# A change to a kernel

A Trainium2 kernel in raw Bass. Each change is traced through the code before it is run; then its result is given, and at the end why.

## The inputs

From the reference program:

~~~python
D_MODEL = 1024
BATCH = 1
SEQ = 256
DEPTH = 2
MEM_LEN = 256
HEAD_DIM = 64
POOL_WINDOWS = (2, 4, 8, 16)
POOL_WIDTH = D_MODEL // 4
POOL_GROUP = POOL_WIDTH // len(POOL_WINDOWS)
DSA_HEADS = 8
DSA_WIDTH = DSA_HEADS * HEAD_DIM
DSA_PATTERNS = ((128, 1), (512, 4), (2048, 16))
DSA_BLOCK = 128
MEM_HEADS = 4
MEM_WIDTH = MEM_HEADS * HEAD_DIM
MIX_WIDTH = POOL_WIDTH + DSA_WIDTH + MEM_WIDTH
IN_WIDTH = POOL_WIDTH + 3 * DSA_WIDTH + MEM_WIDTH
SPLITS = (POOL_WIDTH, POOL_WIDTH + DSA_WIDTH, POOL_WIDTH + 2 * DSA_WIDTH, POOL_WIDTH + 3 * DSA_WIDTH)
ROPE_THETA = 500000.0
ROT_DIM = HEAD_DIM // 4
N_EXPERTS = 64
TOP_K = 8
N_GROUPS = 8
TOPK_GROUPS = 4
D_EXPERT = 256
D_SHARED = 256
ROUTED_SCALE = 2.5
MOE_BLOCK = 128
LN_EPS = 1e-5
DEEPNORM_ALPHA = (2 * DEPTH) ** 0.25
DEEPNORM_BETA = (8 * DEPTH) ** -0.25
kernel_name = "hybrid_pool_dilated_mem_moe_deepnorm"
F32 = jnp.float32
_drawn_inputs = setup_inputs
def setup_inputs(seed: int = 0) -> dict:
    key = jax.random.key(seed)
    ks = jax.random.split(key, 20)
    nrm = lambda k, shape, scale: jax.random.normal(k, shape, F32) * scale
    L, D, E = DEPTH, D_MODEL, N_EXPERTS
    return {
        "x": nrm(ks[0], (BATCH, SEQ, D), 1.0),
        "mem": nrm(ks[1], (BATCH, MEM_LEN, D), 1.0),
        "w_in": nrm(ks[2], (L, D, IN_WIDTH), D ** -0.5),
        "w_pool": nrm(ks[3], (L, len(POOL_WINDOWS), POOL_GROUP, POOL_GROUP), POOL_GROUP ** -0.5),
        "pool_scale": 1.0 + nrm(ks[4], (L, POOL_WIDTH), 0.1),
        "w_mem_kv": nrm(ks[5], (L, D, 2 * MEM_WIDTH), D ** -0.5),
        "w_out": nrm(ks[6], (L, MIX_WIDTH, D), MIX_WIDTH ** -0.5 * DEEPNORM_BETA),
        "ln1_g": 1.0 + nrm(ks[7], (L, D), 0.02),
        "ln1_b": nrm(ks[8], (L, D), 0.02),
        "w_router": nrm(ks[9], (L, D, E), D ** -0.5),
        "router_bias": nrm(ks[10], (L, E), 0.01),
        "w_gate": nrm(ks[11], (L, E, D, D_EXPERT), D ** -0.5),
        "w_up": nrm(ks[12], (L, E, D, D_EXPERT), D ** -0.5),
        "w_down": nrm(ks[13], (L, E, D_EXPERT, D), D_EXPERT ** -0.5 * DEEPNORM_BETA),
        "ws_gate": nrm(ks[14], (L, D, D_SHARED), D ** -0.5),
        "ws_up": nrm(ks[15], (L, D, D_SHARED), D ** -0.5),
        "ws_down": nrm(ks[16], (L, D_SHARED, D), D_SHARED ** -0.5 * DEEPNORM_BETA),
        "ln2_g": 1.0 + nrm(ks[17], (L, D), 0.02),
        "ln2_b": nrm(ks[18], (L, D), 0.02),
    }
def setup_inputs(seed=0):
    import zlib
    import numpy as np
    out = dict(_drawn_inputs(seed))
    spreads = {}
    factors = {}
    for name, (base, spread) in spreads.items():
        noise = np.random.default_rng([zlib.crc32(name.encode()), seed]).standard_normal(out[name].shape)
        drawn = base * np.exp(spread * noise) if base else spread * noise
        out[name] = __import__('jax').numpy.asarray(drawn.astype(out[name].dtype))
    for name, factor in factors.items():
        out[name] = (out[name] * factor).astype(out[name].dtype)
    return out
~~~

## The kernel

This version passes the check below. Parts that the changes do not touch are left out, as marked.

~~~python
from contextlib import ExitStack
import numpy as np
import concourse.bass as bass
from concourse import mybir
F32 = mybir.dt.float32
BF16 = mybir.dt.bfloat16
I32 = mybir.dt.int32
ALU = mybir.AluOpType
ACT = mybir.ActivationFunctionType
AX = mybir.AxisListType
P = 128
DEPTH, D, S = 2, 1024, 256
NT = S // P
KD = D // P
HD = 64
DSA_HEADS, MEM_HEADS = 8, 4
SCALE = HD ** -0.5
WINDOWS = (2, 4, 8, 16)
PATTERNS = ((128, 1), (512, 4), (2048, 16))
ROT = HD // 4
POOL_W = D // 4
E, TOPK, GROUPS, TOP_GROUPS = 64, 8, 8, 4
F = 256
KF = F // P
SLOTS = 32
PAIRS = E // 2
SMALL_W = KD * E + E + 2 * HD + 2
SCRATCH = 9920
BLOCKS = PAIRS // 2
USES = [len(range(g, PAIRS, 3)) for g in range(3)]
ROUNDS = P // SLOTS
ROUTED_SCALE = 2.5
ALPHA = float((2 * DEPTH) ** 0.25)
EPS = 1e-5
BIG = 1e30
GONE = -3e38
CONSTS = {}
# ... lines 38 to 42 left out
NCONST = _at
def constants():
    c = np.zeros((P, NCONST), np.float32)
    def put(name, v):
        c[:, CONSTS[name][0]:CONSTS[name][1]] = v
# ... lines 48 to 52 left out
    half = ROT // 2
# ... lines 54 to 56 left out
    for h in range(0, P, HD):
        for d in range(ROT):
            cos[h + d] = np.cos(ang[:, d % half])
            sin[h + d] = np.sin(ang[:, d % half]) * (-1 if d < half else 1)
    put("cos", cos)
    put("sin", sin)
# ... lines 63 to 77 left out
ROTATE = list(range(32))
ROTATE[0:ROT] = [d + ROT // 2 for d in range(ROT // 2)] + list(range(ROT // 2))
HEAD_PAIRS = (DSA_HEADS + MEM_HEADS) // 2
DSA_PAIRS = DSA_HEADS // 2
def layer_fills(l):
# ... lines 83 to 86 left out
    for c in range(HEAD_PAIRS):
        f += [(f"s{2 * c}", 4), (f"s{2 * c + 1}", 5)]
        f += {0: [("u", 2)], 1: [("qm", 3)], 2: [("pooled", 2)], 3: [("pmix", 3)],
              4: [("wo0", 2), ("wo1", 3)]}.get(c, [])
        f += [(f"pT{2 * c}", 6), (f"pT{2 * c + 1}", 7), (f"o{c}", c % 2 if c < 4 else 0)]
    f += [("wo2", 1), ("xTb0", 6), ("xTb1", 7), ("wo3", 4), ("logit0", 0), ("sh0", 2), ("xTb2", 6), ("xTb3", 7)]
    f += [("logit1", 1), ("sh1", 3), ("cum", 0), ("shT", 6)]
    return f + [(f"acc{i}", i) for i in range(4)]
BANK_OF, ORDER = {}, {}
# ... lines 96 to 101 left out
CHUNKS = ["kv", "q", "k", "v", "uqm", "wo0", "wo1", "sgu", "sd"]
LAST_USE = ["vm", "raw1", "raw3", "v1", "qm", "wo2", "wo3", "sh1", "acc3"]
W_CHUNK = KD * 512
def build(nc, x, xt, memt, dense, shared_dn, small_w, ln1_g, ln1_b, w_gu, w_dn, ln2_g, ln2_b,
          consts, before_ones, pool_mat, out):
    with ExitStack() as ctx:
        def sb(name, shape, dt=F32):
            return ctx.enter_context(nc.sbuf_tensor(name, shape, dt))
        def sem(name):
            return ctx.enter_context(nc.semaphore(name))
        bank = [ctx.enter_context(nc.psum_tensor(f"bank{i}", [P, 512], F32)) for i in range(8)]
        acc = bank[0:4]
        G, H, Y = bank[4], bank[5], bank[6:8]
        slots = sb("slots", [P, 3, 3 * W_CHUNK])
        xs = sb("xs", [P, NT, D])
        xT = sb("xT", [P, KD, S])
        cst = sb("cst", [P, NCONST])
        r8 = sb("r8", [P, 2048])
        small = sb("small", [P, 76])
        identb = sb("identb", [P, P], BF16)
        bo = sb("bo", [P, P])
        sw = sb("sw", [P, SMALL_W])
        power = sb("power", [P, 1])
        scratch = sb("scratch", [P, SCRATCH])
        off = [0]
        def part(n, dt=F32):
            v = scratch[:, off[0]:off[0] + n]
            off[0] += n
            assert off[0] <= SCRATCH, off[0]
            return v if dt == F32 else v.bitcast(dt)
        qkT = part(8 * S).rearrange("p (c s) -> p c s", s=S)
        vv = part(NT * 512).rearrange("p (t n) -> p t n", t=NT)
        qmT = part(2 * S).rearrange("p (c s) -> p c s", s=S)
        kmT = part(2 * S).rearrange("p (c s) -> p c s", s=S)
        mixT = part(KD * S).rearrange("p (c s) -> p c s", s=S)
        vm = part(2 * S).rearrange("p (t n) -> p t n", t=2)
        uu = part(NT * 256).rearrange("p (t n) -> p t n", t=NT)
        pooledT = uu.rearrange("p t n -> p (t n)").rearrange("p (c s) -> p c s", s=S)
        raw = part(2 * 512).rearrange("p (b n) -> p b n", b=2)
        off[0] -= 2 * 512
        probs = [part(2 * 3 * P).rearrange("p (h n) -> p h n", h=2) for _ in range(2)]
        probs += [qkT[:, 4 * c:4 * c + 4, :].rearrange("p (h c) s -> p h (c s)", h=2) for c in range(2)]
        pT = part(2 * 512).rearrange("p (h n) -> p h n", h=2)
        rt = pT[:, 0, :]
        memT = [mixT, xT[:]]
        def prob_of(c):
            return probs[c % 2] if c < DSA_PAIRS else probs[2 + c - DSA_PAIRS]
        off[0] = 0
        xsp = part(NT * 3 * D // 2, BF16).rearrange("p (t s d) -> p t s d", t=NT, s=3)
        xres = part(NT * D).rearrange("p (t d) -> p t d", t=NT)
        yres = xres[:, 0, :]
        off[0] -= D
        xg_odd = part(KD * 2 * P)
        ysp = part(3 * D // 2, BF16).rearrange("p (s d) -> p s d", s=3)
        hh = part(2 * F).rearrange("p (t n) -> p t n", t=NT)
        hT = part(2 * F)
        sg = part(2 * F).rearrange("p (t n) -> p t n", t=NT)
        sel = part(2 * NT * P // 2, BF16).rearrange("p (b t c) -> p b t c", b=2, t=NT)
        selT = part(2 * P // 2, BF16).rearrange("p (b s) -> p b s", b=2)
        pos = part(NT * E)
        w3 = part(NT * E * 3 // 2, BF16).rearrange("p (t e s) -> p t e s", t=NT, s=3)
        off[0] = NT * 3 * D // 2 + D + KD * 2 * P
        sig = part(NT * E)
        biased = part(NT * E)
        masked = part(NT * E)
        chosen = part(NT * E)
        wts = part(NT * E)
        wres = part(NT * E)
        chosenb = part(NT * E // 2, BF16)
        g8 = part(NT * GROUPS * 8)
        gs = part(NT * GROUPS)
        cmp1 = part(GROUPS * GROUPS)
        cmp2 = part(GROUPS * GROUPS)
        rank = part(NT * GROUPS)
        gneg = part(NT * GROUPS)
        top = part(NT * 8)
        assert off[0] <= NT * 3 * D // 2 + D + KD * 2 * P + 3 * D // 2
        counts_i = sb("counts_i", [P, 1], I32)
        xg = [v.rearrange("p (k r e s) -> p k r e s", k=KD, r=2, e=2)
              for v in (xT[:].rearrange("p k s -> p (k s)"), xg_odd)]
        GU = [slots[:, i, 0:2 * W_CHUNK].rearrange("p (e j k n) -> p e j k n", e=2, j=2, k=KD) for i in range(3)]
        DN = [slots[:, i, 2 * W_CHUNK:].rearrange("p (e k n) -> p e k n", e=2, k=KF) for i in range(3)]
        region = [slots[:, 2, i * W_CHUNK:(i + 1) * W_CHUNK] for i in range(3)]
        W = [r.rearrange("p (k n) -> p k n", k=KD) for r in region]
        wr = sw[:, 0:KD * E].rearrange("p (k e) -> p k e", k=KD)
        rb = sw[:, KD * E:KD * E + E]
# ... lines 188 to 191 left out
        def cc(name):
            return cst[:, CONSTS[name][0]:CONSTS[name][1]]
# ... lines 194 to 204 left out
        wrec = small[:, 64:66]
        wslot = small[:, 66:68]
        cntf = small[:, 68:69]
        unread = small[:, 69:70]
# ... lines 209 to 233 left out
        split_hi = sem("split_hi")
        split_rs = sem("split_rs")
        split_rd = sem("split_rd")
# ... lines 237 to 239 left out
        class Pass:
            def __init__(self, tag):
# ... lines 242 to 244 left out
                self.selT_ps = sem(f"{tag}_selT_ps")
                self.selT_sb = sem(f"{tag}_selT_sb")
                self.h_full = sem(f"{tag}_h_full")
                self.silu_rd = sem(f"{tag}_silu_rd")
                self.h_rd = sem(f"{tag}_h_rd")
                self.hT_ps = sem(f"{tag}_hT_ps")
                self.hT_sb = sem(f"{tag}_hT_sb")
                self.y_full = sem(f"{tag}_y_full")
                self.hi_rd = sem(f"{tag}_hi_rd")
                self.res_rd = sem(f"{tag}_res_rd")
                self.mid_rd = sem(f"{tag}_mid_rd")
                self.lo_rd = sem(f"{tag}_lo_rd")
                self.comb = sem(f"{tag}_comb")
                self.w_in = [[sem(f"{tag}_{w}_in{b}") for b in range(3)] for w in ("gu", "dn")]
                self.pos_rd = sem(f"{tag}_pos_rd")
        main = Pass("main")
        more = [Pass(f"more{l}") for l in range(DEPTH)]
        block = ctx.enter_context(nc.Block())
        def stand_alone(eng):
            eng.sem_inc(carried, 1)
        def x_at(l, i, t):
            return x_ready, 4 * l + 2 * i + t + 2
        def x_before(l):
            return x_ready, 4 * l + 1
        def full_at(l, name):
            return full[BANK_OF[name]], ORDER[l, name] + 1
        def read_at(l, name):
            return read[BANK_OF[name]], ORDER[l, name] + 2
        def free_at(l, name):
            return read[BANK_OF[name]], ORDER[l, name] + 1
        def pairs_of_pass(base, body, start=0, ahead=None):
            for q in range(start, PAIRS):
                body(base + q, q, q % 3, q % 2, q // 3, q == 0, q == PAIRS - 1)
                if q == PAIRS // 2 and ahead is not None:
                    ahead()
        count_in = {}
        def load_count(eng, l):
            eng.wait_ge(route_rd, l + 1)
            stand_alone(eng)
            count_in[eng.engine, l] = eng.value_load(counts_i[0:1, 0:1], min_val=0, max_val=S)
        def place(eng, name):
            return f"{name}_{eng.engine}".replace(".", "_")
        def body_of(eng, name):
            return nc.body(place(eng, name), valid_engines=[eng.engine])
        def rounds(eng, l, run):
            eng.wait_ge(main.comb, l * PAIRS + PAIRS)
            stand_alone(eng)
            with eng.Fori(0, ROUNDS - 1) as r:
                run(more[l], l, r, r)
        def more_rounds(eng, run):
            eng.br(place(eng, "on"))
            for l in range(DEPTH):
                with body_of(eng, f"more{l}"):
                    rounds(eng, l, run)
                    eng.br(place(eng, f"on{l}"))
        def begin(eng, l, within):
            within.enter_context(body_of(eng, f"on{l - 1}" if l else "on"))
        def branch(eng, l, within):
            eng.br_lt(count_in[eng.engine, l], SLOTS + 1, on_true=place(eng, f"on{l}"), on_false=place(eng, f"more{l}"))
            within.close()
            if l == DEPTH - 1:
                nc.switch_bb(place(eng, f"on{l}"))
        @block.sync
        def _(sp):
            def chunk(l, c):
                r = c % 3
                if c >= 3:
                    sp.wait_ge(*full_at(l, LAST_USE[c - 3]))
                name = CHUNKS[c]
                if name == "sd":
                    sp.dma_start(region[r][:, 0:KF * D], shared_dn[l]).then_inc(chunk_in[r][0], 16)
                    sp.sem_inc(chunk_in[r][1], 16)
                else:
                    for h in range(2):
                        a, z = h * W_CHUNK // 2, (h + 1) * W_CHUNK // 2
                        sp.dma_start(region[r][:, a:z], dense[l, c][:, a:z]).then_inc(chunk_in[r][h], 16)
            def load_gu(ps, l, q, g):
                sp.dma_start(slots[:, g, 0:2 * W_CHUNK], w_gu[l * PAIRS + q]).then_inc(ps.w_in[0][g], 16)
            def load_dn(ps, l, q, g):
                sp.dma_start(slots[:, g, 2 * W_CHUNK:], w_dn[l * PAIRS + q]).then_inc(ps.w_in[1][g], 16)
            def norms(l, g_, b_):
                sp.dma_start(lng, g_.rearrange("l (o d) -> l o d", o=1)[l].to_broadcast([P, D])).then_inc(ln_in, 16)
                sp.dma_start(lnb, b_.rearrange("l (o d) -> l o d", o=1)[l].to_broadcast([P, D])).then_inc(ln_in, 16)
            def run(ps, l, turn, round_):
                base = turn * PAIRS
                if round_ is not None:
                    for q in range(3):
                        load_gu(ps, l, q, q)
                        load_dn(ps, l, q, q)
                def body(n, q, g, b, use, first, last):
                    sp.wait_ge(ps.h_full, n - 2)
                    load_gu(ps, l, q, g)
                    sp.wait_ge(ps.y_full, 2 * (n - 2))
                    load_dn(ps, l, q, g)
                pairs_of_pass(base, body, 3, (lambda: load_count(sp, l)) if round_ is None else None)
                if round_ is not None:
                    sp.wait_ge(ps.comb, base + PAIRS)
                    stand_alone(sp)
# ... lines 343 to 399 left out
        def _(pe):
            def fill(l, name):
                pe.wait_ge(*free_at(l, name))
                return bank[BANK_OF[name]]
            def filled(l, name, ins):
                ins.then_inc(full[BANK_OF[name]], 1)
            def chunk_wait(l, c, halves=(0, 1)):
                for h in halves:
                    pe.wait_ge(chunk_in[c % 3][h], 48 * l + 16 * (c // 3) + 16)
            def gather(ps, B, quarter, buf, to=G):
                for kk in range(2):
                    k = 2 * quarter + kk
                    for t in range(NT):
                        for s in range(3):
                            m = pe.matmul(to[:].rearrange("p (k x t c) -> p k x t c", k=2, x=4, t=NT)[:, kk, :, t, :],
                                          xsp[:, t, s, k::KD], sel[:, buf, t, :].rearrange("p (x c) -> p x c", x=4),
                                          start=s == 0, stop=s == 2)
                m.then_inc(ps.g_full, 1)
            def turn_sel(ps, q):
                if ps is not main:
                    stand_alone(pe)
                gb = G[:].bitcast(BF16)
                half = sel[:, q // 2 % 2, :, 64 * (q % 2):64 * (q % 2) + 64]
                for t in range(NT):
                    pe.transpose(gb[64 * t:64 * t + 64, 0:P], half[:, t, :], identb[:])
                for t in range(NT):
                    wq = w3[:, t].rearrange("p (r e) s -> p r (e s)", e=2)
                    m = pe.matmul(G[64 * t:64 * t + 64, 256:262], half[:, t, :], wq[:, q, :],
                                  start=True, stop=True)
                m.then_inc(ps.selT_ps, 1)
            def combine(ps, n, b):
                pe.wait_ge(ps.lo_rd, 2 * n + 2)
                for half in range(2):
                    for s in range(3):
                        for t in range(NT):
                            m = pe.matmul(acc[2 * t + half][:, :], selT[64 * t:64 * t + 64, b, :],
                                          ysp[64 * t:64 * t + 64, s, half * 512:(half + 1) * 512],
                                          start=False, stop=False, skip_group_check=True)
                m.then_inc(ps.comb, 1)
            def shared_turn(l):
                o = fill(l, "shT")
                for t in range(NT):
                    pe.wait_ge(*read_at(l, f"sh{t}"))
                    for kc in range(KF):
                        m = pe.transpose(o[:, (2 * t + kc) * P:(2 * t + kc + 1) * P], hh[:, t, kc::KF], ident)
                filled(l, "shT", m)
            def shared_down(l):
                pe.wait_ge(*read_at(l, "shT"))
                chunk_wait(l, 8)
                wd = region[2][:, 0:KF * D].rearrange("p (k n) -> p k n", k=KF)
                for t in range(NT):
                    for half in range(2):
                        name = f"acc{2 * t + half}"
                        o = fill(l, name)
                        for kc in range(KF):
                            m = pe.matmul(o[:, :], hT[:, (2 * t + kc) * P:(2 * t + kc + 1) * P],
                                          wd[:, kc, half * 512:(half + 1) * 512],
                                          start=kc == 0, stop=kc == KF - 1, skip_group_check=True)
                        filled(l, name, m)
            def run(ps, l, turn, round_):
                base = turn * PAIRS
                first_block = turn * BLOCKS
                first_fill = turn * 4 * BLOCKS
                pe.wait_ge(ps.sel_rd, first_block + 1)
                for f in range(4):
                    gather(ps, first_block, f, 0, bank[4 + f])
                pe.wait_ge(ps.g_sb, first_fill + 1)
                if round_ is None:
                    pe.wait_ge(w3_rd, l + 1)
                turn_sel(ps, 0)
                def body(n, q, g, b, use, first, last):
                    B, j = q // 2, q % 2
                    filling = B + 1 < BLOCKS
                    fills = first_fill + 4 * B + 4 + 2 * j
                    if j == 0:
                        pe.wait_ge(ps.g_sb, first_fill + 4 * B + 4)
                    pe.wait_ge(ps.w_in[0][g], (turn * USES[g] + use) * 16 + 16)
                    if not first:
                        pe.wait_ge(ps.hT_sb, n)
                    for k in range(KD):
                        for a in range(2):
                            m = pe.matmul(H[64 * a:64 * a + 64, :], xg[B % 2][:, k, j, a, :],
                                          GU[g][:, a, :, k, :], start=k == 0, stop=k == KD - 1)
                    m.then_inc(ps.h_full, 1)
                    if filling:
                        if j == 0:
                            pe.wait_ge(ps.sel_rd, first_block + B + 2)
                        pe.wait_ge(ps.selT_sb, n + 1)
                        gather(ps, first_block + B + 1, 2 * j, (B + 1) % 2)
                    if not first:
                        combine(ps, n - 1, 1 - b)
                    pe.wait_ge(ps.h_rd, n + 1)
                    for kc in range(KF):
                        m = pe.transpose(H[:, kc * P:(kc + 1) * P], hh[:, 0, kc::KF], ident)
                    m.then_inc(ps.hT_ps, 1)
                    if filling:
                        pe.wait_ge(ps.g_sb, fills + 1)
                        gather(ps, first_block + B + 1, 2 * j + 1, (B + 1) % 2)
                    pe.wait_ge(ps.w_in[1][g], (turn * USES[g] + use) * 16 + 16)
                    pe.wait_ge(ps.hT_sb, n + 1)
                    for half in range(2):
                        if not first:
                            pe.wait_ge(ps.res_rd, 2 * n - 1 + half)
                        for kc in range(KF):
                            for t in range(NT):
                                for a in range(2):
                                    r0 = 64 * t + 32 * a
                                    m = pe.matmul(Y[half][r0:r0 + 32, :], hT[:, kc * P + 64 * a + 32 * t:kc * P + 64 * a + 32 * t + 32],
                                                  DN[g][:, a, kc, half * 512:(half + 1) * 512],
                                                  start=kc == 0, stop=kc == KF - 1)
                        m.then_inc(ps.y_full, 1)
                    if not last:
                        if filling:
                            pe.wait_ge(ps.g_sb, fills + 2)
                        else:
                            pe.wait_ge(ps.selT_sb, n + 1)
                        turn_sel(ps, q + 1)
                pairs_of_pass(base, body, 0, (lambda: load_count(pe, l)) if round_ is None else None)
                combine(ps, base + PAIRS - 1, 1)
            within = ExitStack()
            more_rounds(pe, run)
            for l in range(DEPTH):
# ... lines 522 to 560 left out
                def values(t):
                    if t == 0:
                        chunk_wait(l, 3)
                    o = fill(l, f"v{t}")
                    for k in range(KD):
                        m = pe.matmul(o[:, :], xT[:, k, t * P:(t + 1) * P], W[0][:, k, :],
                                      start=k == 0, stop=k == KD - 1)
                    filled(l, f"v{t}", m)
                def pool_inputs(t):
                    if t == 0:
                        chunk_wait(l, 4)
                        fill(l, "u")
                    o = bank[BANK_OF["u"]]
                    for k in range(KD):
                        m = pe.matmul(o[:, t * 256:(t + 1) * 256], xT[:, k, t * P:(t + 1) * P], W[1][:, k, 0:256],
                                      start=k == 0, stop=k == KD - 1)
                    if t == NT - 1:
                        filled(l, "u", m)
                def memory_queries(j):
                    if j == 0:
                        fill(l, "qm")
                    o = bank[BANK_OF["qm"]]
                    for k in range(KD):
                        m = pe.matmul(o[:, j * S:(j + 1) * S], W[1][:, k, 256 + j * P:256 + (j + 1) * P], xT[:, k, :],
                                      start=k == 0, stop=k == KD - 1)
                    if j == 1:
                        filled(l, "qm", m)
                def pool_tokens():
                    pe.wait_ge(*read_at(l, "u"))
                    pe.wait_ge(pool_in, 16 * l + 16)
                    o = fill(l, "pooled")
                    for g in range(4):
                        h0 = 64 * (g % 2)
                        for t in range(NT):
                            m = pe.matmul(o[h0:h0 + 64, (g // 2) * S:(g // 2 + 1) * S], uu[:, t, 64 * g:64 * g + 64],
                                          pool_sb[:, t, g, :], start=t == 0, stop=t == NT - 1)
                    filled(l, "pooled", m)
                def pool_channels():
                    pe.wait_ge(*read_at(l, "pooled"))
                    pe.wait_ge(small_in, 16 * l + 16)
                    o = fill(l, "pmix")
                    for g in range(4):
                        h0 = 64 * (g % 2)
                        m = pe.matmul(o[h0:h0 + 64, (g // 2) * S:(g // 2 + 1) * S], wp[h0:h0 + 64, g // 2, :],
                                      pooledT[h0:h0 + 64, g // 2, :], start=True, stop=True)
                    filled(l, "pmix", m)
                begun = set()
                def project(i, ks):
# ... lines 609 to 614 left out
                    for k in ks:
                        pe.wait_ge(*read_at(l, "pmix" if k < 2 else f"o{k - 2}"))
                        first = not any(j == i for j, _ in begun)
                        begun.add((i, k))
# ... lines 619 to 640 left out
                def turn_probs(c):
                    src = (0, 1, 2) if c < DSA_PAIRS else (0, 2, 1, 3)
                    for h in range(2):
                        u = 2 * c + h
                        o = fill(l, f"pT{u}")
                        pe.wait_ge(p_rd, 2 * HEAD_PAIRS * l + u + 1)
                        for j, s_ in enumerate(src):
                            m = pe.transpose(o[:, j * P:(j + 1) * P], prob_of(c)[:, h, s_ * P:(s_ + 1) * P], ident)
                        filled(l, f"pT{u}", m)
# ... lines 650 to 712 left out
                def turn_tile(t):
                    pe.wait_ge(*x_at(l, 0, t))
                    for j in range(2):
                        name = f"xTb{2 * t + j}"
                        o = fill(l, name)
                        for kk in range(4):
                            m = pe.transpose(o[:, kk * P:(kk + 1) * P], xs[:, t, 4 * j + kk::KD], ident)
                        filled(l, name, m)
                def router(t):
                    for j in range(2):
                        pe.wait_ge(*read_at(l, f"xTb{2 * t + j}"))
                    o = fill(l, f"logit{t}")
                    for k in range(KD):
                        m = pe.matmul(o[:, 0:E], xT[:, k, t * P:(t + 1) * P], wr[:, k, :],
                                      start=k == 0, stop=k == KD - 1)
                    filled(l, f"logit{t}", m)
                def shared_up(t, ks):
                    if ks[0] == 0:
                        fill(l, f"sh{t}")
                    o = bank[BANK_OF[f"sh{t}"]]
                    for k in ks:
                        m = pe.matmul(o[:, :], xT[:, k, t * P:(t + 1) * P], W[1][:, k, :],
                                      start=k == 0, stop=k == KD - 1)
                    if ks[-1] == KD - 1:
                        filled(l, f"sh{t}", m)
# ... lines 738 to 761 left out
        def _(act):
            def copy(out_, in_, **kw):
                return act.activation(out_, in_, ACT.Copy, **kw)
            def take(l, name):
                act.wait_ge(*full_at(l, name))
                return bank[BANK_OF[name]]
            def evac(l, name, dst):
                copy(dst, take(l, name)[:, :]).then_inc(read[BANK_OF[name]], 1)
            def run(ps, l, turn, round_):
                base = turn * PAIRS
                first_fill = turn * 4 * BLOCKS
                def g_quarter(B, quarter, src=G):
                    act.wait_ge(ps.g_full, first_fill + 4 * B + quarter + 1)
                    dst = xg[B % 2][:, 2 * quarter:2 * quarter + 2].rearrange("p k r e s -> p (k r e s)")
                    copy(dst, src[:, :]).then_inc(ps.g_sb, 1)
                for f in range(4):
                    g_quarter(0, f, bank[4 + f])
                def body(n, q, g, b, use, first, last):
                    act.wait_ge(ps.h_full, n + 1)
                    act.activation(sg[:, 0, :], H[:, 0:F], ACT.Silu).then_inc(ps.silu_rd, 1)
                    if q // 2 + 1 < BLOCKS:
                        for f in range(2):
                            g_quarter(q // 2 + 1, 2 * (q % 2) + f)
                    act.wait_ge(ps.selT_sb, n + 1)
                    for half in range(2):
                        act.wait_ge(ps.y_full, 2 * n + half + 1)
                        copy(ysp[:, 0, half * 512:(half + 1) * 512], Y[half][:, :], scale=wslot[:, b:b + 1])\
                            .then_inc(ps.hi_rd, 1)
                    for half in range(2):
                        act.wait_ge(ps.res_rd, 2 * n + half + 1)
                        copy(ysp[:, 1, half * 512:(half + 1) * 512], yres[:, half * 512:(half + 1) * 512])\
                            .then_inc(ps.mid_rd, 1)
                pairs_of_pass(base, body, 0, (lambda: load_count(act, l)) if round_ is None else None)
            within = ExitStack()
            more_rounds(act, run)
            def prepare(func):
                act.activation(unread, power[:, 0:1], func)
            for l in range(DEPTH):
                begin(act, l, within)
                if l == 0:
                    act.wait_ge(power_set, 1)
                prepare(ACT.Exp)
                evac(l, "kmT", kmT.rearrange("p k s -> p (k s)"))
                evac(l, "vm", vm.rearrange("p k s -> p (k s)"))
                if l:
                    for g in (0, 1, 2):
                        t, j = g // 2, g % 2
                        copy(xT[:, 4 * j:4 * j + 4, t * P:(t + 1) * P],
                             take(l, f"xTa{g}")[:, :].rearrange("p (k s) -> p k s", k=4)).then_inc(read[BANK_OF[f"xTa{g}"]], 1)
                for i in range(4):
                    if i >= 2:
                        act.wait_ge(qk_sb, 4 * l + i - 1)
                    evac(l, f"raw{i}", raw[:, i % 2, :])
                def exps(c):
                    i = c % 2
                    for h in range(2):
                        u = 2 * c + h
                        act.wait_ge(negm_rd, 2 * HEAD_PAIRS * l + u + 1)
                        for t in range(NT):
                            if c < DSA_PAIRS:
                                a, z = ((0, P), (P, 3 * P))[t]
                                src = prob_of(c)[:, h, a:z]
                            else:
                                a, z = t * S, (t + 1) * S
                                src = bank[BANK_OF[f"s{u}"]][:, a:z]
                            m = act.activation(prob_of(c)[:, h, a:z], src, ACT.Exp, bias=negm[i][:, 2 * h + t:2 * h + t + 1],
                                               scale=SCALE, accum_out=den[i][:, 2 * h + t:2 * h + t + 1])
                        m.then_inc(*((exp_rd, 1) if c < DSA_PAIRS else (read[BANK_OF[f"s{u}"]], 1)))
                def turned(c):
                    w = 3 * P if c < DSA_PAIRS else 4 * P
                    if c:
                        act.wait_ge(*full_at(l, f"o{c - 1}"))
                    for h in range(2):
                        name = f"pT{2 * c + h}"
                        s_ = take(l, name)
                        copy(pT[:, h, 0:w], s_[:, 0:w]).then_inc(read[BANK_OF[name]], 1)
                def heads_out(c):
                    name = f"o{c}"
                    copy(mixT[:, 2 + c, :], take(l, name)[:, 0:S]).then_inc(read[BANK_OF[name]], 1)
                exps(0)
                evac(l, "v0", vv[:, 0, :])
# ... lines 843 to 862 left out
                def split(t, part):
                    if part == 0:
                        act.wait_ge(*x_at(l, 0, t))
                        copy(xsp[:, t, 0, :], xs[:, t, :]).then_inc(split_hi, 1)
                    else:
                        act.wait_ge(split_rs, 2 * l + t + 1)
                        copy(xsp[:, t, 1, :], xres[:, t, :]).then_inc(split_hi, 1)
                def turned_tile(t):
                    for j in range(2):
                        name = f"xTb{2 * t + j}"
                        copy(xT[:, 4 * j:4 * j + 4, t * P:(t + 1) * P],
                             take(l, name)[:, :].rearrange("p (k s) -> p k s", k=4)).then_inc(read[BANK_OF[name]], 1)
                def exp_logits(t):
                    name = f"logit{t}"
                    act.activation(sig[:, t * E:(t + 1) * E], take(l, name)[:, 0:E], ACT.Exp, scale=-1.0)\
                        .then_inc(read[BANK_OF[name]], 1)
                def shared_silu(t):
                    act.wait_ge(*full_at(l, f"sh{t}"))
                    act.activation(sg[:, t, :], bank[BANK_OF[f"sh{t}"]][:, 0:F], ACT.Silu).then_inc(ssilu, 1)
                turned_tile(0)
                split(0, 0)
                exp_logits(0)
                turned_tile(1)
                split(1, 0)
                exp_logits(1)
                prepare(ACT.Silu)
                split(0, 1)
                shared_silu(0)
                shared_silu(1)
                evac(l, "shT", hT)
                split(1, 1)
                run(main, l, l, None)
                branch(act, l, within)
        @block.vector
        def _(dve):
            dve.memset(small[:], 0.0)
            dve.memset(power[:], -0.5).then_inc(power_set, 1)
            for s_ in [*read, x_ready]:
                dve.sem_inc(s_, 1)
# ... lines 902 to 904 left out
            def link(ins):
                links[0] += 1
                ins.then_inc(dve_link, 1)
                dve.wait_ge(dve_link, links[0])
            def take(l, name):
                dve.wait_ge(*full_at(l, name))
                return bank[BANK_OF[name]]
            def evac(l, name, dst):
                dve.tensor_copy(dst, take(l, name)[:, :]).then_inc(read[BANK_OF[name]], 1)
            def residual_stats(l, i, t, names):
                for h in range(2):
                    v = xs[:, t, h * 512:(h + 1) * 512]
                    dve.scalar_tensor_tensor(v, v, ALPHA, take(l, names[h])[:, :], ALU.mult, ALU.add)\
                        .then_inc(read[BANK_OF[names[h]]], 1)
                for h in range(2):
                    dve.wait_ge(*read_at(l, names[h]))
                    m = dve.bn_stats(stats[:, t, h, :], xs[:, t, h * 512:(h + 1) * 512])
                link(m)
                dve.bn_aggr(mv[:, t, :], stats[:, t, :, :]).then_inc(var_rd, 1)
            def normalised(l, i, t):
                dve.wait_ge(rstd_rd, 4 * l + 2 * i + t + 1)
                dve.wait_ge(ln_in, 64 * l + 32 * i + 32)
                v = xs[:, t, :]
                link(dve.scalar_tensor_tensor(v, v, mv[:, t, 0:1], lng, ALU.subtract, ALU.mult))
                dve.scalar_tensor_tensor(v, v, rstd[:, t:t + 1], lnb, ALU.mult, ALU.add).then_inc(x_ready, 1)
            def split_residual(l, t):
                dve.wait_ge(split_hi, 4 * l + t + 1)
                dve.tensor_tensor(xres[:, t, :], xs[:, t, :], xsp[:, t, 0, :], ALU.subtract).then_inc(split_rs, 1)
            def split_last(l, t):
                dve.wait_ge(split_hi, 4 * l + 2 + t + 1)
                dve.tensor_tensor(xsp[:, t, 2, :], xres[:, t, :], xsp[:, t, 1, :], ALU.subtract).then_inc(split_rd, 1)
            def weights(l, t):
                def tile(v, n=E):
                    return v[:, t * n:(t + 1) * n]
# ... lines 939 to 949 left out
            def count_slots(l):
                dve.wait_ge(*read_at(l, "cum"))
                dve.tensor_copy(counts_i[:], cntf).then_inc(route_rd, 1)
            def run(ps, l, turn, round_):
                base = turn * PAIRS
                if round_ is not None:
                    dve.tensor_scalar(pos, pos, -float(SLOTS), None, ALU.add).then_inc(ps.pos_rd, 1)
                    dve.wait_ge(ps.pos_rd, round_ + 1)
                slots = cc("slot").unsqueeze(1).to_broadcast([P, 4, SLOTS])
                posv = pos.rearrange("p (t e) -> p t e", t=NT)
                def build_sel(B):
                    for t in range(NT):
                        m = dve.tensor_tensor(sel[:, B % 2, t, :].rearrange("p (e c) -> p e c", e=4), slots,
                                              posv[:, t, 4 * B:4 * B + 4].unsqueeze(2).to_broadcast([P, 4, SLOTS]), ALU.is_equal)
                    m.then_inc(ps.sel_rd, 1)
                def take_selT(n, b):
                    dve.wait_ge(ps.selT_ps, n + 1)
                    dve.tensor_copy(selT[:, b, :], G[:].bitcast(BF16)[:, 0:P])
                    for t in range(NT):
                        for e in range(2):
                            r0 = 64 * t + 32 * e
                            m = dve.tensor_reduce(wslot[r0:r0 + 32, b:b + 1], G[r0:r0 + 32, 256 + 3 * e:259 + 3 * e],
                                                  AX.X, ALU.add)
                    m.then_inc(ps.selT_sb, 1)
                build_sel(0)
                if round_ is None:
                    split_residual(l, 1)
                    split_last(l, 0)
                    split_last(l, 1)
                    weights(l, 0)
                    weights(l, 1)
                    count_slots(l)
                take_selT(base, 0)
                def body(n, q, g, b, use, first, last):
                    if q % 2 == 0 and q // 2 + 1 < BLOCKS:
                        if not first:
                            dve.wait_ge(ps.selT_ps, n)
                        build_sel(q // 2 + 1)
                    dve.wait_ge(ps.silu_rd, n + 1)
                    dve.tensor_tensor(hh[:, 0, :], sg[:, 0, :], H[:, F:2 * F], ALU.mult).then_inc(ps.h_rd, 1)
                    dve.wait_ge(ps.hT_ps, n + 1)
                    dve.tensor_copy(hT[:, 0:F], H[:, 0:F]).then_inc(ps.hT_sb, 1)
                    dve.wait_ge(ps.selT_sb, n + 1)
                    if not first:
                        dve.wait_ge(ps.lo_rd, 2 * n)
                    for half in range(2):
                        dve.wait_ge(ps.hi_rd, 2 * n + half + 1)
                        dve.scalar_tensor_tensor(yres[:, half * 512:(half + 1) * 512], Y[half][:, :], wslot[:, b:b + 1],
                                                 ysp[:, 0, half * 512:(half + 1) * 512], ALU.mult, ALU.subtract)\
                            .then_inc(ps.res_rd, 1)
                    if not last:
                        take_selT(n + 1, 1 - b)
                    for half in range(2):
                        dve.wait_ge(ps.mid_rd, 2 * n + half + 1)
                        dve.tensor_tensor(ysp[:, 2, half * 512:(half + 1) * 512], yres[:, half * 512:(half + 1) * 512],
                                          ysp[:, 1, half * 512:(half + 1) * 512], ALU.subtract).then_inc(ps.lo_rd, 1)
                pairs_of_pass(base, body, 0, (lambda: load_count(dve, l)) if round_ is None else None)
                if round_ is not None:
                    dve.wait_ge(ps.comb, base + PAIRS)
            def last_norm(l):
                dve.wait_ge(main.comb, l * PAIRS + PAIRS)
                for t in range(NT):
                    residual_stats(l, 1, t, (f"acc{2 * t}", f"acc{2 * t + 1}"))
                for t in range(NT):
                    normalised(l, 1, t)
            within = ExitStack()
            more_rounds(dve, run)
            for l in range(DEPTH):
# ... lines 1018 to 1025 left out
                for i in range(4):
# ... lines 1027 to 1029 left out
                    if i:
                        dve.wait_ge(qk_sb, 4 * l + i)
                    dve.tensor_tensor(dst, raw[:, i % 2, :].rearrange("p (c s) -> p c s", s=S), cos2, ALU.mult)
                    link(dve.stream_shuffle(rt, raw[:, i % 2, :], ROTATE))
                    link(dve.tensor_tensor(rt2, rt2, sin2, ALU.mult))
                    dve.tensor_tensor(dst, dst, rt2, ALU.add).then_inc(qk_sb, 1)
                def pool_scaled():
                    dve.wait_ge(small_in, 16 * l + 16)
                    o = take(l, "pmix")
                    for j in range(2):
                        m = dve.tensor_scalar(mixT[:, j, :], o[:, j * S:(j + 1) * S], psc[:, j:j + 1], None, ALU.mult)
                    m.then_inc(read[BANK_OF["pmix"]], 1)
                def maxima(c):
# ... lines 1043 to 1046 left out
                    for h in range(2):
# ... lines 1048 to 1056 left out
                        else:
                            link(dve.tensor_reduce(mx_, o[:, :].rearrange("p (t s) -> p t s", t=NT), AX.X, ALU.max))
                        dve.tensor_scalar(negm[i][:, 2 * h:2 * h + 2], mx_, -SCALE, None, ALU.mult).then_inc(negm_rd, 1)
                def normalise(c):
                    i = c % 2
# ... lines 1062 to 1093 left out
                    def tile(v, n=E):
                        return v[:, t * n:(t + 1) * n]
# ... lines 1096 to 1128 left out
                def expert_outputs(t):
                    dve.wait_ge(ssilu, 2 * l + t + 1)
                    name = f"sh{t}"
                    dve.tensor_tensor(hh[:, t, :], sg[:, t, :], take(l, name)[:, F:2 * F], ALU.mult)\
                        .then_inc(read[BANK_OF[name]], 1)
# ... lines 1134 to 1147 left out
        def _(pool):
            for l in range(DEPTH):
                for i in range(2):
                    for t in range(NT):
                        n = 4 * l + 2 * i + t + 1
                        pool.wait_ge(var_rd, n)
                        pool.tensor_scalar(varp[:, t:t + 1], mv[:, t, 1:2], EPS, None, ALU.add).then_inc(varp_rd, 1)
                        pool.wait_ge(varp_rd, n)
                        pool.tensor_tensor(rstd[:, t:t + 1], varp[:, t:t + 1], power[:, 0:1], ALU.pow).then_inc(rstd_rd, 1)
def kernel(**inputs):
# ... lines 1158 to 1161 left out
    def by_row(w, parts):
        return w.reshape(DEPTH, P, KD, w.shape[-1])[..., parts].reshape(DEPTH, P, -1)
# ... lines 1164 to 1185 left out
    for name, v in given.items():
        v = np.ascontiguousarray(v)
        arrays[f"in_{name}"] = v
        args.append(nc.dram_tensor(f"in_{name}", v.shape, mybir.dt.from_np(v.dtype), kind="ExternalInput").ap())
    args.append(nc.dram_tensor("out_x", (1, S, D), F32, kind="ExternalOutput").ap())
# ... lines 1191 to 1194 left out
~~~

## The check

Each version is built for the chip and then run in the instruction-level simulator with its race detector on. The run must end, and the outputs must be finite and agree with the reference within bounds. A version can fail by a data race, a semaphore race, a deadlock, NaN or inf, wrong values, a read of memory that it has not written, or a refusal by the build. The simulator fills memory that was never written with NaN and refuses most reads of bytes that still belong to an earlier tile.

## Change 1, to the kernel above

~~~diff
--- before.py
+++ after.py
@@ -4,6 +4,7 @@
 from concourse import mybir
 F32 = mybir.dt.float32
 BF16 = mybir.dt.bfloat16
+F32R = mybir.dt.float32r
 I32 = mybir.dt.int32
 ALU = mybir.AluOpType
 ACT = mybir.ActivationFunctionType
@@ -25,7 +26,8 @@
 SLOTS = 32
 PAIRS = E // 2
 SMALL_W = KD * E + E + 2 * HD + 2
-SCRATCH = 9920
+SCRATCH = 9856
+YS_AT = 6144
 BLOCKS = PAIRS // 2
 USES = [len(range(g, PAIRS, 3)) for g in range(3)]
 ROUNDS = P // SLOTS
@@ -122,11 +124,17 @@
         bo = sb("bo", [P, P])
         sw = sb("sw", [P, SMALL_W])
         power = sb("power", [P, 1])
-        scratch = sb("scratch", [P, SCRATCH])
+        low = sb("low", [P, YS_AT])
+        with nc.sbuf_tensor("yparts", [P, 2 * D + 2 * P], F32R) as yparts:
+            pass
+        high = sb("high", [P, SCRATCH - YS_AT])
+        ysp = yparts[:, 0:2 * D].rearrange("p (s d) -> p s d", s=2)
+        selT = yparts[:, 2 * D:].rearrange("p (b s) -> p b s", b=2)
         off = [0]
         def part(n, dt=F32):
-            v = scratch[:, off[0]:off[0] + n]
+            v = low[:, off[0]:off[0] + n] if off[0] < YS_AT else high[:, off[0] - YS_AT:off[0] - YS_AT + n]
             off[0] += n
+            assert off[0] <= YS_AT or off[0] - n >= YS_AT
             assert off[0] <= SCRATCH, off[0]
             return v if dt == F32 else v.bitcast(dt)
         qkT = part(8 * S).rearrange("p (c s) -> p c s", s=S)
@@ -149,17 +157,16 @@
         off[0] = 0
         xsp = part(NT * 3 * D // 2, BF16).rearrange("p (t s d) -> p t s d", t=NT, s=3)
         xres = part(NT * D).rearrange("p (t d) -> p t d", t=NT)
-        yres = xres[:, 0, :]
-        off[0] -= D
+        off[0] -= NT * D
+        hT = part(2 * F)
+        w3 = part(NT * E * 3 // 2, BF16).rearrange("p (t e s) -> p t e s", t=NT, s=3)
+        off[0] += D - 2 * F - NT * E * 3 // 2
         xg_odd = part(KD * 2 * P)
-        ysp = part(3 * D // 2, BF16).rearrange("p (s d) -> p s d", s=3)
+        off[0] += 2 * D + 2 * P
         hh = part(2 * F).rearrange("p (t n) -> p t n", t=NT)
-        hT = part(2 * F)
         sg = part(2 * F).rearrange("p (t n) -> p t n", t=NT)
         sel = part(2 * NT * P // 2, BF16).rearrange("p (b t c) -> p b t c", b=2, t=NT)
-        selT = part(2 * P // 2, BF16).rearrange("p (b s) -> p b s", b=2)
         pos = part(NT * E)
-        w3 = part(NT * E * 3 // 2, BF16).rearrange("p (t e s) -> p t e s", t=NT, s=3)
         off[0] = NT * 3 * D // 2 + D + KD * 2 * P
         sig = part(NT * E)
         biased = part(NT * E)
@@ -175,7 +182,7 @@
         rank = part(NT * GROUPS)
         gneg = part(NT * GROUPS)
         top = part(NT * 8)
-        assert off[0] <= NT * 3 * D // 2 + D + KD * 2 * P + 3 * D // 2
+        assert off[0] <= YS_AT + 2 * D
         counts_i = sb("counts_i", [P, 1], I32)
         xg = [v.rearrange("p (k r e s) -> p k r e s", k=KD, r=2, e=2)
               for v in (xT[:].rearrange("p k s -> p (k s)"), xg_odd)]
@@ -251,8 +258,6 @@
                 self.hT_sb = sem(f"{tag}_hT_sb")
                 self.y_full = sem(f"{tag}_y_full")
                 self.hi_rd = sem(f"{tag}_hi_rd")
-                self.res_rd = sem(f"{tag}_res_rd")
-                self.mid_rd = sem(f"{tag}_mid_rd")
                 self.lo_rd = sem(f"{tag}_lo_rd")
                 self.comb = sem(f"{tag}_comb")
                 self.w_in = [[sem(f"{tag}_{w}_in{b}") for b in range(3)] for w in ("gu", "dn")]
@@ -430,7 +435,7 @@
             def combine(ps, n, b):
                 pe.wait_ge(ps.lo_rd, 2 * n + 2)
                 for half in range(2):
-                    for s in range(3):
+                    for s in range(2):
                         for t in range(NT):
                             m = pe.matmul(acc[2 * t + half][:, :], selT[64 * t:64 * t + 64, b, :],
                                           ysp[64 * t:64 * t + 64, s, half * 512:(half + 1) * 512],
@@ -499,7 +504,7 @@
                     pe.wait_ge(ps.hT_sb, n + 1)
                     for half in range(2):
                         if not first:
-                            pe.wait_ge(ps.res_rd, 2 * n - 1 + half)
+                            pe.wait_ge(ps.lo_rd, 2 * n - 1 + half)
                         for kc in range(KF):
                             for t in range(NT):
                                 for a in range(2):
@@ -787,10 +792,6 @@
                         act.wait_ge(ps.y_full, 2 * n + half + 1)
                         copy(ysp[:, 0, half * 512:(half + 1) * 512], Y[half][:, :], scale=wslot[:, b:b + 1])\
                             .then_inc(ps.hi_rd, 1)
-                    for half in range(2):
-                        act.wait_ge(ps.res_rd, 2 * n + half + 1)
-                        copy(ysp[:, 1, half * 512:(half + 1) * 512], yres[:, half * 512:(half + 1) * 512])\
-                            .then_inc(ps.mid_rd, 1)
                 pairs_of_pass(base, body, 0, (lambda: load_count(act, l)) if round_ is None else None)
             within = ExitStack()
             more_rounds(act, run)
@@ -994,15 +995,11 @@
                         dve.wait_ge(ps.lo_rd, 2 * n)
                     for half in range(2):
                         dve.wait_ge(ps.hi_rd, 2 * n + half + 1)
-                        dve.scalar_tensor_tensor(yres[:, half * 512:(half + 1) * 512], Y[half][:, :], wslot[:, b:b + 1],
-                                                 ysp[:, 0, half * 512:(half + 1) * 512], ALU.mult, ALU.subtract)\
-                            .then_inc(ps.res_rd, 1)
+                        dve.scalar_tensor_tensor(ysp[:, 1, half * 512:(half + 1) * 512], Y[half][:, :], wslot[:, b:b + 1],
+                                                 ysp[:, 0, half * 512:(half + 1) * 512].bitcast(F32), ALU.mult, ALU.subtract)\
+                            .then_inc(ps.lo_rd, 1)
                     if not last:
                         take_selT(n + 1, 1 - b)
-                    for half in range(2):
-                        dve.wait_ge(ps.mid_rd, 2 * n + half + 1)
-                        dve.tensor_tensor(ysp[:, 2, half * 512:(half + 1) * 512], yres[:, half * 512:(half + 1) * 512],
-                                          ysp[:, 1, half * 512:(half + 1) * 512], ALU.subtract).then_inc(ps.lo_rd, 1)
                 pairs_of_pass(base, body, 0, (lambda: load_count(dve, l)) if round_ is None else None)
                 if round_ is not None:
                     dve.wait_ge(ps.comb, base + PAIRS)
~~~

### Trace

1. The diff, in order.
 - New name `F32R`. `SCRATCH` goes from 9920 to 9856, and `YS_AT = 6144` is added.
 - `scratch` becomes `low` (6144 words) and `high` (3712 words). `yparts` (2304 words, F32R) is opened and closed before `high`. `ysp` has two parts, and `selT` is F32R.
 - `part` chooses `low` or `high`.
 - `yres` goes. `hT` and `w3` move to just after `xsp`, and `xg_odd` follows at the old offset. A gap is left for `yparts`.
 - The assertion on the routing buffers changes. `res_rd` and `mid_rd` are removed.
 - PE: `combine` runs two parts, and the down matmuls wait on `lo_rd`.
 - ACT: the middle copy goes.
 - DVE: the residual goes straight to `ysp[:, 1]` and increments `lo_rd`. The third-part subtraction goes.

2. Space and offsets, in words per partition. Attention:
 - `qkT` 0–2048, `vv` to 3072, `qmT` to 3584, `kmT` to 4096, `mixT` to 6144, all in `low`.
 - `vm` 6144–6656, `uu` to 7168, probs 7168–8704, `pT` to 9728, all in `high`.
 
 MoE:
 - `xsp` 0–3072, `xres` 3072–5120, `hT` 3072–3584, `w3` 3584–3776.
 - The skip is 1024-512-192 = 320, so `xg_odd` is 4096–6144.
 - `yparts` is 6144–8448: `ysp` to 8192, then `selT`.
 - `hh` to 8960, `sg` to 9472, `sel` to 9728, `pos` to 9856, which equals `SCRATCH`.
 
 No part straddles 6144. The routing buffers take 1152 words, 6144–7296, under the asserted 8192. The total is 64 words smaller than before, so space is no issue.

3. Does `yparts` lie under `high`? It is released before `high` is allocated, and the layout skips exactly 2D + 2P = 2304 words, so the intended alias is the first 2304 words of `high`. The live MoE buffers in `high` begin at 8448. Within that alias the routing buffers are used only before the first `take_selT`: `weights(l, 1)` precedes it on DVE, and ACT waits `selT_sb >= n + 1` before its first write of `ysp`. No clash there.

4. Are the new operands legal? ACT and DVE write F32R tiles in SBUF from PSUM sources. The DVE residual has one PSUM tensor input and one SBUF input, within the one-PSUM-input limit. `combine` multiplies F32R by F32R with 64 rows and 512 columns, one bank. The 0/1 values of `selT` survive any rounding, and the second part carries what the first loses. Values look sound.

5. Loop semaphores, n = 0. ACT copies both halves, making `hi_rd` 1 and 2. DVE writes `ysp[:, 1]`, making `lo_rd` 1 and 2. At n = 1 PE runs `combine(ps, 0, 0)` on `lo_rd >= 2`, then the down halves wait `lo_rd >= 1` and `>= 2`, and these values are met. At n = 31, the last pair, the waits are 61 and 62, and the final combine needs 64, which DVE reaches. No wait lacks its increment.

6. Can ACT overwrite `ysp[:, 0]` while it is still read? Its copy for n + 1 waits `y_full`, incremented by a down matmul issued after `combine` of n. The Trainium skill's TensorE page says matmuls complete in program order. The same down half waited on `lo_rd` of pair n, so the DVE reader is done as well. DVE's write of `ysp[:, 1]` stands behind `hi_rd`, hence behind the same matmul. `selT` buffer 1-b was last read by combine(n-1), issued before the `turn_sel` that releases `take_selT(n + 1)`. The loop is closed by these waits.

7. `w3` now lies over `xres[:, 0]` and `kmT`. Its writer, `weights`, follows both `split_last` calls on DVE. ACT's read of `xres[:, 0]` in `split(0, 1)` is behind `split_hi`, on which `split_last(l, 0)` waits. At the next layer ACT writes `kmT` only after the PE fill of its bank, later in PE order than every `turn_sel`. That overlap is ordered.

8. `hT` now lies over words 0–511 of `xres[:, 0]`. Its first writer in a layer is ACT: `evac(l, "shT", hT)`, 512 words. Who still needs `xres[:, 0]`?
 - ACT's `split(0, 1)` reads it earlier on the same queue.
 - DVE's `split_last(l, 0)` reads it: `dve.tensor_tensor(xsp[:, t, 2, :], xres[:, t, :], xsp[:, t, 1, :], ALU.subtract)`. It increments `split_rd`. It stands inside DVE's `run`, after `build_sel(0)` and `split_residual(l, 1)`.

9. Is the ACT write held behind that DVE read? For l = 0, ACT's waits before `evac(l, "shT", hT)` are `split_rs >= 1` (from `split_residual(0, 0)`), the `sh0`/`sh1` fills, and the `shT` fill. None is on `split_rd`. PE's `shared_turn` waits `read_at(l, "sh0")` and `read_at(l, "sh1")`, incremented by DVE's `expert_outputs`. Could `expert_outputs` come after `split_last(l, 0)`? DVE's `run` does not contain it. Placed after `run` it would deadlock: `run` waits `silu_rd`, ACT gives that only in its own `run` after the `shT` evacuation, and that evacuation needs `expert_outputs`. So it precedes DVE's `run`, and its increments say nothing about `split_last`.

10. Could the PE lines left out (738 to 761) close it with a wait on `split_rd`? A wait for both tiles before `shared_turn` cannot exist: `split_last(l, 1)` needs `split_hi` 4l + 4, from `split(1, 1)`, which ACT issues after `evac(l, "shT", hT)`, so that would be a cycle. Only a wait for tile 0 alone could help. The old layout needed none there, because `hT` shared no byte with `xres`. The diff adds no wait.

11. The race in numbers: after `expert_outputs(1)`, PE does four transposes and ACT starts the 512-column copy into 3072–3584. Meanwhile DVE does `build_sel(0)`, a 1024-column subtraction, then reads 3072–4096. Nothing orders the two. If ACT gets there first, the third part of x for tile 0 is also computed from `hT` values. The later `hT` writes by DVE are behind `split_last` on their own queue.

12. Weighing: the loop rewrite and the F32R alias hold, through the `y_full`/`lo_rd` chain. The moved `hT` does not: ACT's `shT` evacuation writes bytes that DVE's `split_last(l, 0)` still reads, in layer 0 already. The race detector should report this before any output is compared. The remaining doubt is a tile-0 `split_rd` wait in unseen PE lines. The forecast is a data race.

Verdict before the run: it fails with a data race (chance of passing: 10 in 100).

### Result

The version failed with a data race.

~~~text
RaceCondition: Single-core race (core 0)
READ(low) without proper synchronization with prior op WRITE(low) which is Activation instruction #66, but this READ is only synchronized with Activation instructions through #65.
Prior Instruction I-15254 : ACT Activation wait:S[bank6_full]>=10 out=[dt.float32@low_set+3072:[[6144, 128], [1, 512]]] in=[dt.float32@bank6_set:[[512, 128], [1, 512]], 0, 1, 0] func=ActivationFunctionType.Copy  update:S[bank6_read]++1
Current Instruction I-18091 : DVE TensorTensor wait:S[split_hi]>=3 out=[dt.bfloat16@low_set+2048:[[12288, 128], [1, 1024]]] in=[dt.float32@low_set+3072:[[6144, 128], [1, 1024]], dt.bfloat16@low_set+1024:[[12288, 128], [1, 1024]]] op=AluOpType.subtract  update:S[split_rd]++1
~~~

## Trying a fix

Steps 8 to 11 found it. ACT's WRITE at low+3072, 512 words, behind bank6_full is `evac(l, "shT", hT)`; DVE's READ of 1024 words there, behind split_hi 3, is `split_last(0, 0)`. The write needs a wait on that read's `split_rd` increment.

~~~diff
--- before.py
+++ after.py
@@ -891,4 +891,5 @@
                 shared_silu(0)
                 shared_silu(1)
+                act.wait_ge(split_rd, 2 * l + 1)
                 evac(l, "shT", hT)
                 split(1, 1)
~~~

`split_rd` rises twice a layer, so 2l + 1 marks `split_last(l, 0)`. That needs `split_hi` 4l + 3, given by `split(0, 1)` before the new wait, so no printed cycle arises; the second increment needs `split(1, 1)`, behind it. A left-out DVE or PE line that needs the shT evacuation first could still deadlock, and the F32R operands, the early-released `yparts` and the values are untested. The printed orderings favour a pass. Chance of passing: 80 in 100.

The patched version passed the check.

The run confirms that with the added wait the check passes; the patched version was not run on a chip. The patch cures the fault: the wait counts the very read that ACT must not overtake, and the new layout stays. It gives up the overlap of the shT evacuation, and of the PE work behind it, with DVE's `build_sel(0)`, `split_residual(l, 1)` and `split_last(l, 0)`. The same wait on PE before `shared_turn` would also order the pair.

## Why change 1 failed

The rule, from the message, is that two accesses to the same bytes from different engines, at least one of them a write, need synchronization between them. A queue does not order another engine. Before the change no such wait was needed: `hT` lay at 8192–8704, clear of `xres`.

A chip would be exposed too (not run): the Trainium skill's architecture page calls unsynced concurrent access to one memory a real hazard. With the write first, half of tile 0's third `xsp` part would be computed from `hT` values.

The trace in hindsight. The forecast was right. Steps 8 and 9 decided it. Step 8 holds, and so does the conclusion of step 9.

Step 11 is false in "after `expert_outputs(1)`, PE does four transposes": `shared_turn` makes four in all, but only the two of t = 1 stand behind `read_at(l, "sh1")`.

Step 9's "ACT's waits before `evac(l, "shT", hT)` are" gives an incomplete list. `x_at` and the `xTb` and `logit` fills are waited on too, none of them on `split_rd`.

Step 7 rests on the left-out body of `weights` and the left-out PE fill of `kmT`; the patched version passed with that overlap in place. Step 10's doubt, a tile-0 wait on `split_rd` in unseen PE lines, is settled by the message.

To carry over. When a scratch buffer is moved onto another buffer's bytes, list every writer of the moved name, including uses outside the main loop, and find for each the wait, direct or through a chain, that puts it after the old tenant's last use on another engine. Where the old tenant is written again, find in the same way what puts that write after the moved buffer's last use.
